# A change to a kernel

A Trainium2 kernel in raw Bass. Each change is traced through the code before it is run; then its result is given, and at the end why.

## The inputs

From the reference program:

~~~python
D_MODEL = 1024
BATCH = 1
SEQ = 512
DEPTH = 2
GRID_W = 64
CTX_LEN = 256
HEAD_DIM = 64
BLOCK = 128
EPS = 1e-6
ROPE_THETA = 10000.0
NEG_INF = -1e30
A_HEADS = 4
A_KV_HEADS = 2
WINDOW = 128
B_HEADS = 4
B_Q_RANK = 192
B_KV_RANK = 128
B_NOPE = 64
B_ROPE = 32
B_V = 64
C_HEADS = 4
C_QK = 32
C_V = 64
D_HEADS = 4
D_KV_HEADS = 2
N_EXPERTS = 16
CAPACITY_FACTOR = 2
D_EXPERT = 1024
A_COLS = A_HEADS * HEAD_DIM + 2 * A_KV_HEADS * HEAD_DIM
B_COLS = B_Q_RANK + B_KV_RANK + B_ROPE
C_COLS = 4 * C_HEADS * C_QK + C_HEADS * C_V
D_COLS = D_HEADS * HEAD_DIM + 2 * D_KV_HEADS * HEAD_DIM
IN_COLS = A_COLS + B_COLS + C_COLS + D_COLS
COL_SPLITS = (A_COLS, A_COLS + B_COLS, A_COLS + B_COLS + C_COLS)
MIX_WIDTH = A_HEADS * HEAD_DIM + B_HEADS * B_V + C_HEADS * C_V + D_HEADS * HEAD_DIM
kernel_name = "hybrid_parallel_heads_diffusion_block"
_drawn_inputs = setup_inputs
def setup_inputs(seed: int = 0) -> dict:
    key = jax.random.key(seed)
    ks = jax.random.split(key, 24)
    D, L = D_MODEL, DEPTH
    def nrm(i, shape, s):
        return jax.random.normal(ks[i], shape, jnp.float32) * s
    def gain(i, shape):
        return 1.0 + nrm(i, shape, 0.02)
    return {
        "x": nrm(0, (BATCH, SEQ, D), 1.0),
        "c": nrm(1, (BATCH, D), 1.0),
        "ctx": nrm(2, (BATCH, CTX_LEN, D), 1.0),
        "c_ctx": nrm(3, (D,), 1.0),
        "w_mod": nrm(4, (L, D, 6 * D), 0.5 * D ** -0.5),
        "b_mod": nrm(5, (L, 6 * D), 0.02),
        "g_attn": gain(6, (L, D)),
        "g_ffn": gain(7, (L, D)),
        "w_in": nrm(8, (L, D, IN_COLS), D ** -0.5),
        "a_sink": nrm(9, (L, A_HEADS), 0.5),
        "b_q_norm": gain(10, (L, B_Q_RANK)),
        "b_w_uq": nrm(11, (L, B_Q_RANK, B_HEADS * (B_NOPE + B_ROPE)), B_Q_RANK ** -0.5),
        "b_kv_norm": gain(12, (L, B_KV_RANK)),
        "b_w_ukv": nrm(13, (L, B_KV_RANK, B_HEADS * (B_NOPE + B_V)), B_KV_RANK ** -0.5),
        "c_lambda": nrm(14, (L, 4, C_QK), 0.1),
        "c_subln": gain(15, (L, C_V)),
        "d_q_norm": gain(16, (L, HEAD_DIM)),
        "d_k_norm": gain(17, (L, HEAD_DIM)),
        "w_out": nrm(18, (L, MIX_WIDTH, D), MIX_WIDTH ** -0.5),
        "w_router": nrm(19, (L, D, N_EXPERTS), D ** -0.5),
        "w_gate": nrm(20, (L, N_EXPERTS, D, D_EXPERT), D ** -0.5),
        "w_up": nrm(21, (L, N_EXPERTS, D, D_EXPERT), D ** -0.5),
        "w_down": nrm(22, (L, N_EXPERTS, D_EXPERT, D), D_EXPERT ** -0.5),
        "g_final": gain(23, (D,)),
    }
def setup_inputs(seed=0):
    import zlib
    import numpy as np
    out = dict(_drawn_inputs(seed))
    spreads = {}
    factors = {'g_attn': 8.0,
     'g_ffn': 5.832,
     'a_sink': 8.0,
     'b_q_norm': 8.0,
     'b_w_uq': 2.691,
     'b_kv_norm': 8.0,
     'c_lambda': 2.997,
     'c_subln': 8.0,
     'd_q_norm': 8.0,
     'd_k_norm': 8.0,
     'g_final': 2.905}
    for name, (base, spread) in spreads.items():
        noise = np.random.default_rng([zlib.crc32(name.encode()), seed]).standard_normal(out[name].shape)
        drawn = base * np.exp(spread * noise) if base else spread * noise
        out[name] = __import__('jax').numpy.asarray(drawn.astype(out[name].dtype))
    for name, factor in factors.items():
        out[name] = (out[name] * factor).astype(out[name].dtype)
    return out
~~~

## The kernel

This version passes the check below. Parts that the changes do not touch are left out, as marked.

~~~python
import math
from contextlib import ExitStack
import concourse.bass as bass
import numpy as np
from concourse import mybir
f32 = mybir.dt.float32
u32 = mybir.dt.uint32
ALU = mybir.AluOpType
ACT = mybir.ActivationFunctionType
AX = mybir.AxisListType
P = 128
D, L = 1024, 2
KD = D // P
CTX, LAT = 256, 512
TC, TL = CTX // P, LAT // P
TT = TC + TL
NTOK = CTX + LAT
# ... lines 18 to 25 left out
NE, FE = 16, 1024
CAP_L, CAP_C = 2 * LAT // NE, 2 * CTX // NE
QUAD = 4
# ... lines 29 to 33 left out
SLOTS = 20
# ... lines 35 to 56 left out
def attention_plan(tiles):
# ... lines 58 to 60 left out
    for s in range(n + LAG + 2):
# ... lines 62 to 71 left out
        mult = None
        if v is not None or s >= n:
            mult, waiting = waiting, v
        plan.append((s if s < n else None, v, mult, jobs, ready.get(s + 1)))
    last = len(tiles) - 1
# ... lines 77 to 99 left out
def jobs_of_quad(with_ctx):
    tiles = list(range(TT)) if with_ctx else list(range(TC, TT))
# ... lines 102 to 112 left out
def backbone_program(nc, A, out):
    ctx = ExitStack()
    with ctx:
        def sb(name, cols, dt=f32, rows=P):
            return ctx.enter_context(nc.sbuf_tensor(name, [rows, cols], dt))
        def sem(name):
            return ctx.enter_context(nc.semaphore(name))
        def view(tensor, p0, n, col, *dims):
            w = tensor.shape[1]
            return bass.AP(tensor, p0 * w + col, [[w, n], *[list(d) for d in dims]])
        X = sb("X", TT * D)
        ident = sb("ident", P)
        iota = sb("iota", LAT)
        mask = sb("mask", 2 * P)
        modrow = sb("modrow", L * 3 * 512)
        modcol = sb("modcol", L * 96)
        eff = sb("eff", L * 32)
        gtb = sb("gtb", 2 * D)
        rope = sb("rope", 3 * TL * 48)
        gD = sb("gD", L * 384)
        gC = sb("gC", L * 64)
        gcol = sb("gcol", L * 16)
        bgcol = sb("bgcol", L * 3)
# ... lines 136 to 142 stand in the diff
        scm = sb("scm", KD * 32)
        ss = sb("ss", 16)
        pw = sb("pw", 24)
        mx = sb("mx", 2 * SLOTS)
        nb = sb("nb", 2 * SLOTS)
        rs = sb("rs", 2 * SLOTS)
        rr = sb("rr", 2 * SLOTS)
        esk = sb("esk", 2 * 4)
        kk = sb("kk", 8)
        LI = sb("LI", 16)
        LG = sb("LG", 16)
        AR = 36864
        ar = sb("arena", AR)
# ... lines 156 to 166 left out
        KT, VV, QN = 0, 6144, 10752
        QNW = 1152
        MS1, MS2 = QN + 640, 5 * NTOK
        QN_AT = {"A": 0, "B": 256, "C1": 640, "D": 896}
        QT, WOUT, PB, OS = 17664, 23808, 32000, 22784
        PT = (32000 + 3072, 32000 + 3840, OS + 256)
        RING, SLOT = 0, 2048
        SW = (384, 256)
        RSTAGES = (2, 3)
        def places(l):
            at, p = RSTAGES[l] * QUAD * SLOT, {}
            for name, cols in (("XST", KD * SW[l]), ("HID", SW[l] // P * D), ("HIDT", KD * SW[l]), ("XG", SW[l] // P * D),
                               ("STL", 2 * LAT + (CTX if l == 0 else 0))):
                p[name] = at
                at += cols
            assert at <= 36864
# ... lines 183 to 189 stand in the diff
            p["n"], p["t0"] = n, (0 if l == 0 else TC)
            return p
        idx = sb("idx", 64, u32)
        LIU = sb("LIU", 12, u32)
        pwa, pwr = sb("pwa", 8), sb("pwr", 8)
        TMP = 36608
        tmp = ar[:, TMP:TMP + 256]
        psS = [ctx.enter_context(nc.psum_tensor(f"psS{i}", [P, 1024], f32)) for i in range(2)]
# ... lines 198 to 201 left out
        def bank(b, p0=0, n=P, col=0, w=512):
            t, c = BANKS[b]
            return t[p0:p0 + n, c + col:c + col + w]
        def bankv(b, p0, n, col, *dims):
            t, c = BANKS[b]
            return view(t, p0, n, c + col, *dims)
# ... lines 208 to 213 left out
        s_pin, s_pout = sem("pow_base_ready"), sem("pow_done")
        s_eff = sem("gains_ready")
        s_lamx = sem("lambda_exponents")
        s_fin0 = sem("final_squares")
        s_out = sem("out_stored")
        s_fin = sem("final_ready")
        s_xd = sem("rows_stored")
# ... lines 221 to 227 stand in the diff
        s_w = [sem(f"ring_slot{i}") for i in range(12)]
        def slot_filled(l, q, st, e):
            n = RSTAGES[l]
            base = 96 + 384 * l if st % n < 2 else 0
            return s_w[st % n * QUAD + e], q * (16 * 12 // n) + (base + 16 * (st // n + 1))
        block = ctx.enter_context(nc.Block())
        PLANS = [attention_plan(list(range(TT))), attention_plan(list(range(TC, TT)))]
        TILES = [list(range(TT)), list(range(TC, TT))]
        NCONST = 7 + 12 * L
        rows = nc.dram_tensor("normed_rows", (NTOK, D), f32).ap()
        FP = [places(l) for l in range(L)]
        gfin = ar[:, XN:XN + D]
        @block.sync
        def _(sp):
            def load(dst, src, s, columns=False):
                sp.dma_start(dst, src, allow_slow_non_contiguous=columns).then_inc(s, 16)
# ... lines 244 to 263 left out
            def mod_chunk(n):
# ... lines 265 to 274 left out
                else:
                    sp.wait_ge(s_mused, KD) if i == 1 else sp.wait_ge(Z[0]["ht"], 2 * TT)
# ... lines 277 to 290 left out
            for l in range(L):
# ... lines 292 to 296 left out
                for sec, (_, c0, _, nc_) in enumerate(SECTIONS):
# ... lines 298 to 303 left out
                    if sec >= 2:
                        sp.wait_ge(z["proj"], (sec - 1) * TT)
# ... lines 306 to 320 left out
                with sp.Fori(0, NQ) as q:
                    for st in range(12):
                        m, hf, kh = stage_of(st)
                        w = A[("w_gate", "w_up", "w_down")[m]][l]
                        sp.wait_ge(z["wused"], q * 12 + (st + 1))
                        for e in range(QUAD):
                            slot = st % RSTAGES[l] * QUAD + e
                            load(ar[:, RING + slot * SLOT:RING + (slot + 1) * SLOT].rearrange("p (k n) -> p k n", k=4),
                                 w[bass.ds(q * QUAD + e, 1), kh * 512:(kh + 1) * 512, hf * 512:(hf + 1) * 512]
                                 .rearrange("e (k p) n -> p (e k) n", p=P), s_w[slot])
            sp.wait_ge(Z[L - 1]["ffn_done"], L)
            F = FP[L - 1]
            load(gfin, A["g_final"].partition_broadcast(P), s_x)
            for t in range(TL):
                sp.wait_ge(s_fin, t + 1)
                load(out[0, t * P:(t + 1) * P, :], ar[:, FIN + t * D:FIN + (t + 1) * D], s_out)
            sp.wait_ge(s_out, 16 * TL)
        PBANKS = (2, 3)
# ... lines 339 to 344 stand in the diff
                nonlocal done
                base = done
                with pool.Fori(0, n) as i:
                    pool.wait_ge(s_pin, i + (base + 1))
                    nc.gpsimd.tensor_tensor(pw[:, 8:16], pw[:, 0:8], pw[:, 16:24], ALU.pow).then_inc(s_pout, 1)
                done += n
            for l in range(L):
                z = Z[l]
                powers(1 + 2 * TT)
# ... lines 354 to 356 left out
                nx, F = SW[l] // P, FP[l]
                pool.wait_ge(s_xd, 16 * (l * TT + len(TILES[l])))
                for q in range(NQ):
                    pool.wait_ge(z["want"], q + 1)
                    for i in range(nx):
                        c = 8 + q if i == 2 else 2 * q + i
                        nc.gpsimd.indirect_dma_start(
                            out=ar[:, F["XG"] + i * D:F["XG"] + (i + 1) * D], out_offset=None, in_=rows,
                            in_offset=bass.IndirectOffsetOnAxis(ap=LIU[:, c:c + 1], axis=0),
                            bounds_check=NTOK - 1).then_inc(z["xg"], 16)
            powers(1)
        @block.tensor
        def _(pe):
            def mm(o, lhsT, rhs, start=True, stop=True):
                return nc.tensor.matmul(o, lhsT, rhs, start=start, stop=stop)
            def tr(o, in_, n=P):
                return nc.tensor.transpose(o, in_, ident[0:n, 0:n])
# ... lines 374 to 395 left out
            for l in range(L):
# ... lines 397 to 414 left out
                pe.wait_ge(z["htev"], TT)
                pe.wait_ge(z["htevd"], TT)
                NB = PBANKS[l]
                for tau in range(NSTEP + 4):
# ... lines 419 to 440 left out
                    if 0 <= b < TT:
# ... lines 442 to 448 left out
                        tr(bank(5, col=256, w=P), ar[:, BN + 192:BN + 320]).then_inc(z["bt"], 1)
                    b = tau - 2
                    if 0 <= b < TT:
# ... lines 452 to 462 left out
                        mm(bank(7), ar[:, CKVT:CKVT + P], wukv[:, :]).then_inc(z["bs"], 1)
# ... lines 464 to 477 left out
                tiles, mj = TILES[l], 0
                def job(kind, i, r):
                    nonlocal mj
                    t = tiles[i]
                    if mj:
                        pe.wait_ge(z["me"], mj)
                    else:
                        pe.wait_ge(z["bsd"], TT)
                        pe.wait_ge(z["bsa"], TT)
# ... lines 487 to 493 left out
                    elif kind == "T":
                        pe.wait_ge(z["Cn"], i + 1)
# ... lines 496 to 498 left out
                    else:
                        if i == 0 and r == 0:
                            pe.wait_ge(z["wo"], 80 * (l + 1))
                        pe.wait_ge(z["Og"], 4 * (i + 1))
# ... lines 503 to 505 left out
                    last.then_inc(z["mj"], 1)
# ... lines 507 to 513 left out
                for s, v, pv, jobs, ahead in PLANS[l]:
                    if s is not None:
                        i, slot = divmod(s, SLOTS)
                        if s == 1:
                            pe.wait_ge(z["gtev"], 4)
                        if slot == 0:
                            pe.wait_ge(z["me"], 3 if i == 0 else 6 * i)
                        if s >= 2:
                            pe.wait_ge(z["P"], s - 1)
                        rows = 96 if 4 <= slot < 8 else P
# ... lines 524 to 527 left out
                        last.then_inc(z["S"], 1)
                    if v is not None:
                        i, u = divmod(v, TURNS)
                        s0 = i * SLOTS + LAST_SLOT[u]
                        pe.wait_ge(z["mixed"], v + 1)
                        if 8 <= u < 12:
                            s0 -= 1
                        if v:
                            pe.wait_ge(z["PTa"], v)
                            pe.wait_ge(z["PTd"], v)
# ... lines 538 to 540 left out
                        last.then_inc(z["T"], 1)
                    if pv is not None:
                        i, u = divmod(pv, TURNS)
                        pe.wait_ge(z["PTa"], pv + 1)
                        pe.wait_ge(z["PTd"], pv + 1)
                        kt = keys_of(tiles[i], LAST_SLOT[u])
                        if pv >= 4 and (u % 4 == 0 if 8 <= u < 12 else u % 4 == 1):
                            pe.wait_ge(z["Og"], i * 4 + u // 4)
                        if 8 <= u < 12:
# ... lines 550 to 552 left out
                            last.then_inc(z["O"], 1)
                        elif u % 2:
                            for n, k in enumerate(kt):
                                for h in range(2):
                                    a, b = PT[(pv - 1 + h) % 3] + n * P, VV + k * 768 + VCOL[u] + 64 * h
                                    last = mm(psO[64 * h:64 * h + 64, u % 4 // 2 * P:(u % 4 // 2 + 1) * P], ar[:, b:b + 64],
                                              ar[:, a:a + P], n == 0, n == len(kt) - 1)
                            last.then_inc(z["O"], 2)
                    for j in jobs:
                        job(*j)
                pe.wait_ge(z["me"], mj)
                pe.sem_inc(z["wused"], RSTAGES[l])
                F = FP[l]
                gates(5, "fht", (0, 1, 2, 3))
                pe.wait_ge(z["fhtev"], 4)
                tl = TILES[l]
# ... lines 569 to 581 stand in the diff
                for s in streams:
# ... lines 583 to 598 stand in the diff
                    pe.wait_ge(z["dup"], 2 * l + n + 1)
                    tr(bank(5 + n, 0, P, 0, 48), ar[0:48, F["DUP"] + n * P:F["DUP"] + n * P + P], 48).then_inc(z["dupT"], 1)
                wc = l == 0
                JL = jobs_of_quad(wc)
                NJ = len(JL)
                W = SW[l]
                NX = W // P
# ... lines 606 to 612 stand in the diff
                    kind, x = JL[n]
                    if n >= 2:
                        read(q, n - 2)
                    b = 6 + n % 2
                    if kind == "G":
                        for i in range(NX):
                            a = F["XG"] + i * D + x * P
                            last = tr(bank(b, col=i * P, w=P), ar[:, a:a + P])
                    elif kind == "H":
# ... lines 622 to 633 left out
                    last.then_inc(z["jp"], 1)
                def big(q, st):
# ... lines 636 to 638 left out
                    for pr in range(2):
                        for e in (2 * pr, 2 * pr + 1):
                            pe.wait_ge(*slot_filled(l, q, st, e))
                        for k, e in ((k, 2 * pr + j) for k in range(4) for j in range(2)):
                            a = src + (kh * 4 + k) * W + e * CAP_L
                            r = RING + (st % RSTAGES[l] * QUAD + e) * SLOT + k * 512
                            last = mm(bank(b0 + e // 2, 64 * (e % 2), 64), ar[:, a:a + CAP_L], ar[:, r:r + 512],
                                      kh == 0 and k == 0, kh == 1 and k == 3)
                    if wc:
                        for k in range(4):
                            for e in range(QUAD):
                                a = src + (kh * 4 + k) * W + 256 + e * CAP_C
                                r = RING + (st % RSTAGES[l] * QUAD + e) * SLOT + k * 512
                                last = mm(bank(b0 + 2, 32 * e, 32), ar[:, a:a + CAP_C], ar[:, r:r + 512],
                                          kh == 0 and k == 0, kh == 1 and k == 3)
# ... lines 654 to 669 stand in the diff
                    big(q, 2)
                    big(q, 3)
                    pe.wait_ge(z["silu"], q * 2 + 1)
                    big(q, 4)
                    big(q, 5)
                    pe.wait_ge(z["prod"], q * 2 + 1)
                    for n in range(4):
                        small(q, n)
                    big(q, 6)
                    big(q, 7)
                    pe.wait_ge(z["silu"], q * 2 + 2)
                    pe.wait_ge(z["jd"], q * ndve + 4)
                    big(q, 8)
                    pe.wait_ge(z["prod"], q * 2 + 2)
                    for n in range(4, 8):
                        small(q, n)
                    pe.wait_ge(z["jd"], q * ndve + 8)
                    big(q, 9)
                    if not final:
                        pe.wait_ge(z["xg"], q * (16 * NX) + 32 * NX)
# ... lines 690 to 692 left out
                        pe.sem_inc(z["want"], 1)
# ... lines 694 to 696 left out
                    pe.wait_ge(z["st"], q + 1)
# ... lines 698 to 705 left out
                def small_c(q, n):
# ... lines 707 to 715 left out
                    last.then_inc(z["jp"], 1)
# ... lines 717 to 720 left out
                pe.sem_inc(z["ffn_done"], 1)
        @block.scalar
        def _(act):
            def a_(o, i, f=ACT.Copy, **kw):
                return nc.scalar.activation(o, i, f, **kw)
            act.wait_ge(s_const, 16 * NCONST)
            a_(sc[:, :], sc[:, :], ACT.Silu).then_inc(s_silu, 1)
            act.wait_ge(s_lamx, 1)
            for l in range(L):
                a_(lam[:, l * 8 + 2:l * 8 + 4], lam[:, l * 8:l * 8 + 2], ACT.Exp).then_inc(s_lamx, 1)
            for l in range(L):
# ... lines 732 to 736 left out
                for t in range(TT):
                    if t:
                        act.wait_ge(z["sq"], t)
                    a_(ar[:, JUNK:JUNK + D], X[:, t * D:(t + 1) * D], ACT.Square, accum_out=ss[:, t:t + 1]).then_inc(z["sq"], 1)
# ... lines 741 to 751 left out
                for tau in range(NSTEP + 4):
                    if tau < NSTEP and uses_act(*STEPS[tau]):
# ... lines 754 to 759 left out
                        if name == "B":
                            if t:
                                act.wait_ge(z["bsq"], 2 * t if l == 0 else 2 * t - min(t, TC))
                            if not noq:
                                a_(ar[:, JUNK:JUNK + B_QR], bank(b, w=B_QR), ACT.Square, accum_out=ss[:, 6:7]).then_inc(z["bsq"], 1)
                            a_(ar[:, JUNK + 256:JUNK + 384], bank(b, col=B_QR, w=B_KVR), ACT.Square,
                               accum_out=ss[:, 7:8]).then_inc(z["bsq"], 1)
                            act.wait_ge(z["pdve"], t + 1)
                            act.sem_inc(z["pact"], 1)
                        elif name == "A":
# ... lines 770 to 778 left out
                            if t < TC:
                                act.wait_ge(z["pact"], int(ACT_DONE[tau]))
                                act.wait_ge(z["kn"], n)
                                act.sem_inc(z["kn"], 1)
                        elif name == "C1":
# ... lines 784 to 787 left out
                            a_(ar[:, KN + n % 2 * 384:KN + n % 2 * 384 + 256], bank(b, col=256, w=256)).then_inc(z["pact"], 1)
                            act.wait_ge(z["pact"], int(ACT_DONE[tau]))
                            act.wait_ge(z["kn"], n)
                            act.sem_inc(z["kn"], 1)
                        elif name == "C2":
                            a_(ar[:, v + 384:v + 640], bank(b, w=256)).then_inc(z["pact"], 1)
                        else:
# ... lines 795 to 798 left out
                            a_(ar[:, SQ + q0:SQ + 384], bank(b, col=q0, w=384 - q0), ACT.Square).then_inc(z["dsq"], 1)
                            act.wait_ge(z["dsq"], 2 * t + 1)
                            act.sem_inc(z["pact"], 1)
# ... lines 802 to 813 left out
                    if 0 <= b < TT:
# ... lines 815 to 819 left out
                        a_(view(ar, 0, P, VV + b * 768 + 128, (64, 4), (1, 64)), bankv(7, 0, P, 64, (128, 4), (1, 64))).then_inc(z["bsa"], 1)
# ... lines 821 to 834 left out
                tiles = TILES[l]
                mj = 0
                def job(kind, i, r):
# ... lines 838 to 842 left out
                    act.wait_ge(z["mj"], mj)
                    qt = QT + i % 2 * SLOTS * P
                    if kind == "T":
                        a = QN + t * QNW + 4 * P
                        last = a_(ar[:, a:a + 256], bank(7, w=256))
                    elif r == 1:
                        last = a_(ar[0:96, qt + 4 * P:qt + 8 * P], bank(7, 0, 96, 0, 512))
                    else:
                        s0 = 0 if r == 0 else 16
                        for j in range(2):
                            last = a_(view(ar, 64 * j, 64, qt + (s0 + j) * P, (2 * P, 2), (1, P)),
                                      bankv(7, 64 * j, 64, 0, (P, 2), (1, P)))
                        if r == 0:
                            for j in range(4):
# ... lines 857 to 862 stand in the diff
                for n, b in enumerate((4, 5, 6, 3)):
                    act.wait_ge(z["gt"], n + 1)
                    a_(gtb[:, n * 512:(n + 1) * 512], bank(b)).then_inc(z["gtev"], 1)
                for s, v, pv, jobs, ahead in PLANS[l]:
                    if v is not None:
                        i, u = divmod(v, TURNS)
                        act.wait_ge(z["T"], v + 1)
                        if v >= 3:
                            act.wait_ge(z["O"], v - 2)
                        w = min(len(keys_of(tiles[i], LAST_SLOT[u])), 4) * P
                        a = PT[v % 3]
                        a_(ar[:, a:a + w], psT[:, 0:w]).then_inc(z["PTa"], 1)
                    if s is not None:
                        i, slot = divmod(s, SLOTS)
                        par = i % 2 * SLOTS + slot
                        act.wait_ge(z["nb"], s + 1)
                        if s >= 4:
                            i4, s4 = divmod(s - 4, SLOTS)
                            u4 = next(u for u, x in enumerate(LAST_SLOT) if x >= s4)
                            act.wait_ge(z["T"], i4 * TURNS + u4 + 1)
                        n = len(keys_of(tiles[i], slot)) * P
                        a = PB + s % 4 * NTOK
                        if slot < 4:
                            a_(esk[:, i % 2 * 4 + slot:i % 2 * 4 + slot + 1], sink[:, l * 8 + slot:l * 8 + slot + 1], ACT.Exp,
# ... lines 887 to 916 stand in the diff
                act.wait_ge(z["pe_ex"], 2 * l + 1)
                c0 = tl[0] * NE
                a_(ar[:, F["PRB"] + c0:F["PRB"] + TT * NE], ar[:, F["PRB"] + c0:F["PRB"] + TT * NE], ACT.Exp).then_inc(z["pe_ex"], 1)
                wc = l == 0
                NJ = len(jobs_of_quad(wc))
                R = RSTAGES[l]
                def modulated(x, b):
                    a = F["XST"] + x * W
                    k = l * 32 + 16 + x
                    m = l * 96 + 48 + x
                    if wc:
                        a_(ar[:, a + 256:a + 384], bank(b, col=256, w=P), ACT.Identity, scale=eff[:, k + 8:k + 9],
                           bias=modcol[:, m + 8:m + 9])
                    a_(ar[:, a:a + 256], bank(b, w=256), ACT.Identity, scale=eff[:, k:k + 1],
                       bias=modcol[:, m:m + 1]).then_inc(z["ja"], 1)
                def gated(q, hf):
                    act.wait_ge(z["wused"], q * 12 + (R + 2 + 4 * hf))
                    for i in range(W // P):
# ... lines 935 to 943 stand in the diff
                    for x in range(KD):
                        act.wait_ge(z["jp"], q * NJ + (KD + x + 1))
                        modulated(x, 6 + x % 2)
                gated(NQ - 1, 0)
                gated(NQ - 1, 1)
            for t in range(TL):
                act.wait_ge(Z[L - 1]["ffn_done"], L)
                if t:
                    act.wait_ge(s_fin0, t)
                a_(ar[:, FJ:FJ + D], X[:, (TC + t) * D:(TC + t + 1) * D], ACT.Square, accum_out=ss[:, t:t + 1]).then_inc(s_fin0, 1)
        @block.vector
        def _(dve):
# ... lines 956 to 958 left out
            def link(ins):
                chain[0] += 1
                ins.then_inc(s_dve, 1)
                dve.wait_ge(s_dve, chain[0])
            def rsqrt_begin(sums, n, count):
                link(V.tensor_scalar(pw[:, 0:n], sums, 1.0 / count, EPS, ALU.mult, ALU.add))
                powers[0] += 1
                dve.sem_inc(s_pin, 1)
# ... lines 967 to 978 left out
            V.tensor_copy(view(scm, 0, P, 0, (1, 2), (32, KD)), view(sc, 0, P, 0, (KD, 2), (1, KD))).then_inc(s_scm, 1)
# ... lines 980 to 984 left out
            dve.sem_inc(s_lamx, 1)
# ... lines 986 to 993 left out
            def mod_rows(g):
                dve.wait_ge(s_bm, 16 * 8)
                dve.wait_ge(s_mused, KD * (g + 1))
                V.tensor_tensor(modrow[:, g * 512:(g + 1) * 512], modrow[:, g * 512:(g + 1) * 512], bank(2),
                                ALU.add).then_inc(s_mrow, 1)
            def mod_columns(g):
# ... lines 1000 to 1005 left out
                if r != 1:
# ... lines 1007 to 1011 left out
                    if f == 0:
                        dve.sem_inc(s_eff, 1)
# ... lines 1014 to 1023 left out
            for l in range(L):
                z = Z[l]
                dve.wait_ge(z["sq"], TT)
                rsqrt(ss[:, 0:TT], TT, D)
                for t in range(TT):
                    V.tensor_scalar(ar[:, XN + t * D:XN + (t + 1) * D], X[:, t * D:(t + 1) * D], pwr[:, t:t + 1], None,
                                    ALU.mult).then_inc(z["xn"], 1)
# ... lines 1031 to 1042 left out
                dve.wait_ge(z["ht"], 2 * TT)
                for tau in range(NSTEP + 4):
# ... lines 1045 to 1048 left out
                    if tau < NSTEP and uses_dve(*STEPS[tau]):
# ... lines 1050 to 1058 left out
                        if name == "B":
# ... lines 1060 to 1071 left out
                            dve.sem_inc(z["bn"], 1)
# ... lines 1073 to 1078 left out
                            dve.sem_inc(z["pdve"], 1)
                        else:
# ... lines 1081 to 1084 left out
                            if name == "D":
# ... lines 1086 to 1091 left out
                                dve.sem_inc(z["dsq"], 1)
# ... lines 1093 to 1116 left out
                            dve.sem_inc(z["pdve"], 1)
                            if n:
                                dve.wait_ge(z["kn"], n)
                            dve.sem_inc(z["kn"], 1)
                    b = tau - 2
                    if 0 <= b < TT:
# ... lines 1123 to 1138 left out
                        dve.sem_inc(z["bsd"], 1)
# ... lines 1140 to 1142 left out
                        dve.sem_inc(z["kn"], 1)
                tiles, mj = TILES[l], 0
                def job(kind, i, r):
# ... lines 1146 to 1148 left out
                    if kind == "O":
                        dve.wait_ge(z["mj"], mj)
# ... lines 1151 to 1153 left out
                        V.tensor_tensor(X[:, x:x + 512], X[:, x:x + 512], bank(7), ALU.add).then_inc(z["me"], 1)
                for r in range(3):
                    job("Q", 0, r)
                for s, v, pv, jobs, ahead in PLANS[l]:
                    if ahead is not None:
# ... lines 1159 to 1167 left out
                        if 8 <= u < 12:
# ... lines 1169 to 1171 left out
                            V.scalar_tensor_tensor(ar[:, a:a + n], ar[:, b:b + n], kk[:, 0:1], ar[:, a:a + n],
                                                   ALU.mult, ALU.add).then_inc(z["mixed"], 1)
                        else:
                            V.tensor_scalar(ar[:, b:b + n], ar[:, b:b + n], rr[:, p1:p1 + 1], None, ALU.mult).then_inc(z["mixed"], 1)
                    if s is not None:
                        i, slot = divmod(s, SLOTS)
# ... lines 1178 to 1180 left out
                        S = psS[s % 2]
                        dve.wait_ge(z["S"], s + 1)
# ... lines 1183 to 1192 left out
                        if slot < 4:
                            V.tensor_scalar(nb[:, par:par + 1], mx[:, par:par + 1], -SCALE[slot], sink[:, l * 8 + 4 + slot:l * 8 + 5 + slot],
                                            ALU.mult, ALU.min).then_inc(z["nb"], 1)
                        else:
                            V.tensor_scalar(nb[:, par:par + 1], mx[:, par:par + 1], -SCALE[slot], None, ALU.mult).then_inc(z["nb"], 1)
                    if v is not None:
                        i, u = divmod(v, TURNS)
                        dve.wait_ge(z["T"], v + 1)
                        if v >= 3:
                            dve.wait_ge(z["O"], v - 2)
                        w = len(keys_of(tiles[i], LAST_SLOT[u])) * P
                        a = PT[v % 3]
                        if w > 512:
                            V.tensor_copy(ar[:, a + 512:a + w], psT[:, 512:w]).then_inc(z["PTd"], 1)
                        else:
                            dve.sem_inc(z["PTd"], 1)
                    if pv is not None and pv % 4 == 3:
# ... lines 1210 to 1212 left out
                        dve.wait_ge(z["O"], pv + 1)
                        if g == 2:
                            if i:
                                dve.wait_ge(z["mj"], jobs_through_values(PLANS[l], i - 1))
                            link(V.reciprocal(view(rr, 0, P, p0 + 8, (2, 4)), view(rs, 0, P, p0 + 8, (2, 4))))
                            V.tensor_tensor(view(ar, 0, P, OS, (128, 2), (64, 2), (1, 64)),
                                            bankv(6, 0, P, 0, (256, 2), (192, 2), (1, 64)),
                                            view(rr, 0, P, p0 + 8, (4, 2), (2, 2), (0, 64)), ALU.mult).then_inc(z["Og"], 1)
                        else:
                            o = QN + tiles[i] * QNW + 2 * g * P
                            V.tensor_copy(ar[:, o:o + 256], bank(6, w=256)).then_inc(z["Og"], 1)
                        if g == 2:
                            dve.wait_ge(z["Og"], 4 * i + 3)
# ... lines 1226 to 1228 left out
                    if pv is not None and pv % TURNS == 12:
                        o = OS
                        rsqrt_end(4)
                        link(V.tensor_tensor(view(ar, 0, P, o, (64, 4), (1, 64)), view(ar, 0, P, o, (64, 4), (1, 64)),
                                             view(pwr, 0, P, 0, (1, 4), (0, 64)), ALU.mult))
                        link(V.tensor_tensor(view(ar, 0, P, o, (64, 4), (1, 64)), view(ar, 0, P, o, (64, 4), (1, 64)),
                                             view(gC, 0, P, l * 64, (0, 4), (1, 64)), ALU.mult))
                        dve.sem_inc(z["Cn"], 1)
                    for j in jobs:
                        job(*j)
# ... lines 1239 to 1261 stand in the diff
                dve.wait_ge(z["pe_ex"], 2 * l + 2)
                link(V.tensor_reduce(tmp[:, 8:8 + nt], pv3(PRB), AX.X, ALU.add))
                link(V.reciprocal(tmp[:, 16:16 + nt], tmp[:, 8:8 + nt]))
                V.tensor_tensor(pv3(PRB), pv3(PRB), bc3(16), ALU.mult).then_inc(z["prb"], 1)
# ... lines 1266 to 1300 stand in the diff
                NJ = len(JL)
                NX = SW[l] // P
                R = RSTAGES[l]
                ndve = NJ - KD
                STL, HID, HIDT = F["STL"], F["HID"], F["HIDT"]
                def selection(pairs, quads):
                    for pr in range(2):
                        last = V.tensor_scalar(ar[:, STL + pr * LAT:STL + (pr + 1) * LAT], iota[:, :], pairs(pr), None, ALU.is_equal)
                    if wc:
                        last = V.tensor_scalar(ar[:, STL + 2 * LAT:STL + 2 * LAT + CTX], iota[:, 0:CTX], quads, None, ALU.is_equal)
                    last.then_inc(z["st"], 1)
                def quad(q, final, col):
                    def small(n):
                        kind, x = JL[n]
                        b = 6 + n % 2
                        dve.wait_ge(z["jp"], q * NJ + (n + 1 - (KD if final and n >= 16 else 0)))
# ... lines 1317 to 1322 left out
                        ins.then_inc(z["jd"], 1)
                    for hf in range(2):
                        dve.wait_ge(z["wused"], q * 12 + (R + 4 + 4 * hf))
                        dve.wait_ge(z["silu"], q * 2 + (hf + 1))
# ... lines 1327 to 1329 left out
                        last.then_inc(z["prod"], 1)
                        for n in range(4):
                            small(4 * hf + n)
                    selection(lambda pr: col(LI, q * 2 + pr), col(LI, q + 8))
                    for hf in range(2):
                        dve.wait_ge(z["wused"], q * 12 + (R + 10 + 2 * hf))
                        for i in range(NX):
                            a = HID + i * D + hf * 512
                            g = (D if i == 2 else 0) + hf * 512
                            last = V.scalar_tensor_tensor(ar[:, a:a + 512], bank(3 * hf + i), col(LG, q + 8 if i == 2 else q * 2 + i),
                                                          gtb[:, g:g + 512], ALU.mult, ALU.mult)
                        last.then_inc(z["y"], 1)
                    for n in range(16, NJ):
# ... lines 1343 to 1348 stand in the diff
                dve.sem_inc(z["xready"], 1)
            dve.wait_ge(s_fin0, TL)
            rsqrt(ss[:, 0:TL], TL, D)
            dve.wait_ge(s_x, 16 * 5)
            for t in range(TL):
                V.scalar_tensor_tensor(ar[:, FIN + t * D:FIN + (t + 1) * D], X[:, (TC + t) * D:(TC + t + 1) * D],
                                       pwr[:, t:t + 1], gfin, ALU.mult, ALU.mult).then_inc(s_fin, 1)
# ... lines 1356 to 1358 left out
    col = np.arange(P)
    before = np.where(col[None, :] >= col[:, None], 0.0, NEG)
    after = np.where(col[None, :] <= col[:, None], 0.0, NEG)
# ... lines 1362 to 1393 left out
~~~

## The check

Each version is built for the chip and then run in the instruction-level simulator with its race detector on. The run must end, and the outputs must be finite and agree with the reference within bounds. A version can fail by a data race, a semaphore race, a deadlock, NaN or inf, wrong values, a read of memory that it has not written, or a refusal by the build. The simulator fills memory that was never written with NaN and refuses most reads of bytes that still belong to an earlier tile. The race detector takes semaphore waits and drains, with what follows from them, as order. Queue order serves between TensorE's matmuls and transposes, except in the row-tile case below; on another engine it does not order a compute instruction's write after an earlier compute instruction's read, whatever the distance. It also counts as data races, when nothing orders them, two engines on one PSUM bank and 32-partition quadrant, reads included; two matmuls from different row tiles of one tiling mode into one bank and quadrant; and two Pool instructions in which different Q7 cores both read or both write the same 16 partitions, the cores being counted from each operand's start partition. A wait on an engine's compute instruction covers its earlier compute instructions. Most reads of SBUF or PSUM bytes last written under another tensor's name are refused, padding included.

## Change 1, to the kernel above

~~~diff
--- before.py
+++ after.py
@@ -136,7 +136,7 @@
         sinkn = sb("sinkn", L * 4)
         sink = sb("sink", L * 8)
         lam = sb("lam", L * 8)
-        wrt = sb("wrt", L * KD * NE)
+        wrt = sb("wrt", L * KD * NE + NE)
         wuq = sb("wuq", 2 * 384)
         wukv = sb("wukv", 512)
         sc = sb("sc", 2 * KD)
@@ -183,7 +183,7 @@
             at = RSTAGES[l] * QUAD * SLOT
             n = NTOK if l == 0 else LAT
             for name, cols in (("XN2", n * KD), ("HT2", n * KD), ("AFF", LAT), ("VAL", 64), ("DUP", 2 * P), ("LGT", NTOK),
-                               ("PRB", TT * NE)):
+                               ("PRB", TT * NE), ("LG4", TT * NE)):
                 p[name] = at
                 at += cols
             assert at <= TMP
@@ -221,7 +221,7 @@
         def sems(l, names):
             return {n: sem(f"{n}_{l}") for n in names.split()}
         Z = [sems(l, "sq xn ht htev htevd gt gtev win0 win1 proj pact pdve dsq bsq bn bt btev bs bsa bsd kn kpe kt "
-                     "S nb P Cn mixed T PTa PTd O Og mj me fxn_sq fxn fht fhtev wused st jp ja jd silu prod y qd xg want gt0") for l in range(L)]
+                     "S nb P Cn mixed T PTa PTd O Og mj me fxn_sq fxn fht fhtev fhtevd wused st jp ja jg jd silu prod y qd xg want gt0") for l in range(L)]
         once = {n: sem(n) for n in "wb wo qz lg lgev lt pe_ex prb at dup dupT ffn_done xready".split()}
         for z in Z:
             z.update(once)
@@ -339,6 +339,7 @@
         POWS = [1 + 2 * TT + len(TILES[l]) + 1 for l in range(L)]
         @block.gpsimd
         def _(pool):
+            nc.gpsimd.memset(wrt[:, L * KD * NE:], 0.0)
             nc.gpsimd.memset(modrow[:, :], 0.0).then_inc(s_bm0, 1)
             done = 0
             def powers(n):
@@ -569,13 +570,18 @@
                 for n in range(len(tl) * 2):
                     t, g = tl[n // 2], n % 2
                     pe.wait_ge(z["fxn"], n // 2 + 1)
-                    if n >= 4:
-                        pe.wait_ge(z["fhtev"], n + 1)
+                    if 4 <= n < 8:
+                        pe.wait_ge(z["fhtev"], n - 3)
+                    elif n >= 8 and g == 0:
+                        pe.wait_ge(z["fhtev"], n // 2 + 1)
+                    elif n >= 8:
+                        pe.wait_ge(z["fhtevd"], n // 2 - 3)
                     for c in range(4):
                         a = F["XN2"] + (t - F["t0"]) * D + (4 * g + c) * P
-                        last = tr(bank(n % 4, col=c * P, w=P), ar[:, a:a + P])
+                        last = tr(bank((4 + n) % 8, col=c * P, w=P), ar[:, a:a + P])
                     last.then_inc(z["fht"], 1)
-                pe.wait_ge(z["fhtev"], 4 + 2 * len(tl))
+                pe.wait_ge(z["fhtev"], 4 + len(tl))
+                pe.wait_ge(z["fhtevd"], len(tl))
                 if l == 0:
                     pe.wait_ge(s_x, 16 * 4)
                 streams = [0, 1] if l == 0 else [0]
@@ -583,16 +589,16 @@
                     c0, n = ((CTX, LAT), (0, CTX))[s]
                     c0 -= F["t0"] * P
                     for k in range(KD):
-                        last = mm(bank(s, 0, NE, 0, n), wrt[:, l * P + k * NE:l * P + (k + 1) * NE],
-                                  ar[:, F["HT2"] + k * F["n"] + c0:F["HT2"] + k * F["n"] + c0 + n], k == 0, k == KD - 1)
+                        last = mm(bank(s, 32 * (k % 4), 32, 0, n), wrt[:, l * P + k * NE:l * P + k * NE + 32],
+                                  ar[:, F["HT2"] + k * F["n"] + c0:F["HT2"] + k * F["n"] + c0 + n], k < 4, k >= 4)
                 last.then_inc(z["lg"], 1)
                 pe.wait_ge(z["lgev"], l + 1)
                 for t in tl:
-                    last = tr(bank(2, col=t * NE, w=NE), ar[0:NE, F["LGT"] + t * P:F["LGT"] + (t + 1) * P], NE)
+                    last = tr(bank(2 + t // 4, col=t % 4 * P, w=P), ar[:, F["LGT"] + t * P:F["LGT"] + (t + 1) * P])
                 last.then_inc(z["lt"], 1)
                 pe.wait_ge(z["prb"], l + 1)
                 for t in tl:
-                    o = bank(3, 0, NE, (t - TC) * P, P) if t >= TC else bank(4, 0, NE, t * P, P)
+                    o = bank(0, 0, NE, (t - TC) * P, P) if t >= TC else bank(1, 0, NE, t * P, P)
                     last = tr(o, ar[:, F["PRB"] + t * NE:F["PRB"] + (t + 1) * NE])
                 last.then_inc(z["at"], 1)
                 for n in range(2):
@@ -606,7 +612,7 @@
                 nact, ndve = KD, NJ - KD
                 def read(q, n):
                     if JL[n][0] == "G":
-                        pe.wait_ge(z["ja"], q * nact + (n - KD + 1 + KD))
+                        pe.wait_ge(z["ja"], q * nact + (n - KD + 1 + KD // 2))
                     else:
                         pe.wait_ge(z["jd"], q * ndve + sum(k != "G" for k, _ in JL[:n + 1]))
                 def small(q, n):
@@ -654,16 +660,17 @@
                     last.then_inc(z["wused"], 1)
                 pe.wait_ge(z["xg"], 16 * NX)
                 for n in range(KD):
-                    if n >= 2:
-                        pe.wait_ge(z["ja"], n - 1)
+                    if n >= 4:
+                        pe.wait_ge(z[("ja", "jg")[n % 2]], n // 2 - 1)
                     for i in range(NX):
                         a = F["XG"] + i * D + n * P
-                        last = tr(bank(n % 2, col=i * P, w=P), ar[:, a:a + P])
+                        last = tr(bank(n % 4, col=i * P, w=P), ar[:, a:a + P])
                     last.then_inc(z["gt0"], 1)
-                pe.wait_ge(z["ja"], KD)
+                pe.wait_ge(z["ja"], KD // 2)
+                pe.wait_ge(z["jg"], KD // 2)
                 pe.sem_inc(z["want"], 1)
                 def quad(q, final):
-                    pe.wait_ge(z["ja"], q * nact + nact)
+                    pe.wait_ge(z["ja"], q * nact + KD // 2)
                     pe.wait_ge(z["qd"], q + 1)
                     big(q, 0)
                     big(q, 1)
@@ -857,6 +864,11 @@
                                 last = a_(view(ar, 32 * j, 32, qt + (8 + j) * P, (4 * P, 2), (1, P)),
                                           bankv(7, 32 * j, 32, 256, (P, 2), (1, P)))
                     last.then_inc(z["me"], 1)
+                def squares(i):
+                    act.wait_ge(z["me"], 6 * (i + 1))
+                    t = tiles[i]
+                    a = QN + t * QNW if i < len(tiles) - 1 else WOUT + 6 * D
+                    a_(ar[:, a:a + D], X[:, t * D:(t + 1) * D], ACT.Square, accum_out=ss[:, t:t + 1]).then_inc(z["fxn_sq"], 1)
                 act.wait_ge(z["qz"], l + 1)
                 for r in range(3):
                     job("Q", 0, r)
@@ -887,30 +899,24 @@
                                bias=nb[:, par:par + 1])
                         a_(ar[:, a:a + n], psS[s % 2][:, 0:n], ACT.Exp, bias=nb[:, par:par + 1], scale=SCALE[slot],
                            accum_out=rs[:, par:par + 1]).then_inc(z["P"], 1)
+                        if slot == 10 and i:
+                            squares(i - 1)
                     for j in jobs:
                         job(*j)
                 tl = TILES[l]
                 F, W = FP[l], SW[l]
-                for n, t in enumerate(tl):
-                    act.wait_ge(z["me"], 6 * len(tl))
-                    if n:
-                        act.wait_ge(z["fxn_sq"], n)
-                    a_(ar[:, F["HT2"]:F["HT2"] + D], X[:, t * D:(t + 1) * D], ACT.Square,
-                       accum_out=ss[:, t:t + 1]).then_inc(z["fxn_sq"], 1)
+                squares(len(tl) - 1)
                 for n in range(4):
                     act.wait_ge(z["fht"], n + 1)
                     a_(gtb[:, n * 512:(n + 1) * 512], bank(n)).then_inc(z["fhtev"], 1)
-                for n in range(len(tl) * 2):
-                    t, g = tl[n // 2], n % 2
-                    act.wait_ge(z["fht"], 4 + n + 1)
+                for n, t in enumerate(tl):
+                    act.wait_ge(z["fht"], 4 + 2 * n + 1)
                     s = 0 if t >= TC else 1
-                    if g == 0:
-                        x = F["XN2"] + (t - F["t0"]) * D
-                        act.dma_start(rows[t * P:(t + 1) * P, :], ar[:, x:x + D]).then_inc(s_xd, 16)
-                    for c in range(4):
-                        k = 4 * g + c
+                    x = F["XN2"] + (t - F["t0"]) * D
+                    act.dma_start(rows[t * P:(t + 1) * P, :], ar[:, x:x + D]).then_inc(s_xd, 16)
+                    for k in range(4):
                         h = F["HT2"] + k * F["n"] + (t - F["t0"]) * P
-                        last = a_(ar[:, h:h + P], bank(n % 4, col=c * P, w=P), ACT.Identity,
+                        last = a_(ar[:, h:h + P], bank((4 + 2 * n) % 8, col=k * P, w=P), ACT.Identity,
                                   scale=eff[:, l * 32 + 16 + s * 8 + k:l * 32 + 16 + s * 8 + k + 1],
                                   bias=modcol[:, l * 96 + 48 + s * 8 + k:l * 96 + 48 + s * 8 + k + 1])
                     last.then_inc(z["fhtev"], 1)
@@ -935,9 +941,9 @@
                         a = F["HID"] + i * D + hf * 512
                         last = a_(ar[:, a:a + 512], bank(i), ACT.Silu)
                     last.then_inc(z["silu"], 1)
-                for x in range(KD):
+                for x in range(0, KD, 2):
                     act.wait_ge(z["gt0"], x + 1)
-                    modulated(x, x % 2)
+                    modulated(x, x % 4)
                 with act.Fori(0, NQ - 1) as q:
                     gated(q, 0)
                     gated(q, 1)
@@ -1239,23 +1245,36 @@
                 tl = TILES[l]
                 t0 = tl[0]
                 F = FP[l]
-                PRB, AFF, VAL, DUP, LGT = (F[n] for n in ("PRB", "AFF", "VAL", "DUP", "LGT"))
+                PRB, AFF, VAL, DUP, LGT, LG4 = (F[n] for n in ("PRB", "AFF", "VAL", "DUP", "LGT", "LG4"))
                 dve.wait_ge(z["fxn_sq"], len(tl))
                 rsqrt(ss[:, t0:TT], len(tl), D)
                 for n, t in enumerate(tl):
                     V.tensor_scalar(ar[:, F["XN2"] + (t - t0) * D:F["XN2"] + (t - t0 + 1) * D], X[:, t * D:(t + 1) * D], pwr[:, n:n + 1], None,
                                     ALU.mult).then_inc(z["fxn"], 1)
+                for n, t in enumerate(tl):
+                    dve.wait_ge(z["fht"], 4 + 2 * n + 2)
+                    s = 0 if t >= TC else 1
+                    for k in range(4, 8):
+                        h = F["HT2"] + k * F["n"] + (t - t0) * P
+                        last = V.tensor_scalar(ar[:, h:h + P], bank((5 + 2 * n) % 8, col=(k - 4) * P, w=P),
+                                               eff[:, l * 32 + 16 + s * 8 + k:l * 32 + 16 + s * 8 + k + 1],
+                                               modcol[:, l * 96 + 48 + s * 8 + k:l * 96 + 48 + s * 8 + k + 1], ALU.mult, ALU.add)
+                    last.then_inc(z["fhtevd"], 1)
                 dve.wait_ge(z["lg"], l + 1)
                 if l == 0:
-                    V.tensor_copy(ar[0:NE, LGT:LGT + CTX], bank(1, 0, NE, 0, CTX))
-                V.tensor_copy(ar[0:NE, LGT + CTX:LGT + NTOK], bank(0, 0, NE, 0, LAT)).then_inc(z["lgev"], 1)
+                    V.tensor_copy(ar[:, LGT:LGT + CTX], bank(1, w=CTX))
+                V.tensor_copy(ar[:, LGT + CTX:LGT + NTOK], bank(0)).then_inc(z["lgev"], 1)
                 dve.wait_ge(z["lt"], l + 1)
                 nt = len(tl)
                 def pv3(a):
                     return view(ar, 0, P, a + t0 * NE, (NE, nt), (1, NE))
                 def bc3(c):
                     return view(ar, 0, P, TMP + c, (1, nt), (0, NE))
-                lt_ = bankv(2, 0, P, t0 * NE, (NE, nt), (1, NE))
+                V.tensor_reduce(view(ar, 0, P, LG4 + t0 * NE, (NE, TL - t0), (1, NE)), bankv(2, 0, P, t0 * P, (P, TL - t0), (1, NE), (32, 4)),
+                                AX.X, ALU.add)
+                link(V.tensor_reduce(view(ar, 0, P, LG4 + TL * NE, (NE, TT - TL), (1, NE)), bankv(3, 0, P, 0, (P, TT - TL), (1, NE), (32, 4)),
+                                     AX.X, ALU.add))
+                lt_ = view(ar, 0, P, LG4 + t0 * NE, (NE, nt), (1, NE))
                 link(V.tensor_reduce(tmp[:, 0:nt], lt_, AX.X, ALU.max))
                 link(V.tensor_tensor(pv3(PRB), lt_, bc3(0), ALU.subtract))
                 dve.sem_inc(z["pe_ex"], 1)
@@ -1266,35 +1285,36 @@
                 link(V.memset(ar[0:48, AFF:AFF + LAT], -1.0))
                 link(V.memset(ar[0:48, DUP:DUP + 2 * P], 0.0))
                 dve.wait_ge(z["at"], l + 1)
-                link(V.tensor_copy(ar[0:NE, AFF:AFF + LAT], bank(3, 0, NE, 0, LAT)))
+                link(V.tensor_copy(ar[0:NE, AFF:AFF + LAT], bank(0, 0, NE, 0, LAT)))
                 if l == 0:
-                    link(V.tensor_copy(ar[32:48, AFF:AFF + CTX], bank(4, 0, NE, 0, CTX)))
+                    link(V.tensor_copy(ar[32:48, AFF:AFF + CTX], bank(1, 0, NE, 0, CTX)))
                 for r in range(CAP_L // 8):
                     v8 = ar[0:48, VAL + 8 * r:VAL + 8 * r + 8]
                     link(V.max(v8, ar[0:48, AFF:AFF + LAT]))
                     link(V.max_index(idx[0:48, 8 * r:8 * r + 8], v8, ar[0:48, AFF:AFF + LAT]))
                     if r < CAP_L // 8 - 1:
                         link(V.match_replace(ar[0:48, AFF:AFF + LAT], v8, ar[0:48, AFF:AFF + LAT], -2.0))
-                for n in range(2):
+                for n, dst in enumerate((LI, LG)):
                     o = DUP + n * P
                     srcs = [idx[0:NE, :], idx[32:48, :]] if n == 0 else [ar[0:NE, VAL:VAL + 64], ar[32:48, VAL:VAL + 64]]
                     for j in range(2):
-                        link(V.tensor_copy(ar[0:NE, o + 64 * j:o + 64 * j + 64], srcs[0]))
+                        last = V.tensor_copy(ar[0:NE, o + 64 * j:o + 64 * j + 64], srcs[0])
                     if l == 0:
                         for j in range(4):
-                            link(V.tensor_copy(ar[32:48, o + 32 * j:o + 32 * j + 32], srcs[1][:, 0:32]))
-                    dve.sem_inc(z["dup"], 1)
-                for n, dst in enumerate((LI, LG)):
+                            last = V.tensor_copy(ar[32:48, o + 32 * j:o + 32 * j + 32], srcs[1][:, 0:32])
+                    last.then_inc(z["dup"], 1)
                     dve.wait_ge(z["dupT"], 2 * l + n + 1)
-                    for j in range(2):
-                        link(V.tensor_copy(view(dst, 64 * j, 64, 0, (1, 8)), bankv(5 + n, 64 * j, 64, j, (2, 8))))
                     if l == 0:
                         for j in range(4):
-                            link(V.tensor_copy(view(dst, 32 * j, 32, 8, (1, 4)), bankv(5 + n, 32 * j, 32, 32 + j, (4, 4))))
-                link(V.tensor_scalar(LIU[:, 0:8], LI[:, 0:8], float(CTX), None, ALU.add))
-                if l == 0:
-                    link(V.tensor_copy(LIU[:, 8:12], LI[:, 8:12]))
-                dve.sem_inc(z["want"], 1)
+                            last = V.tensor_copy(view(dst, 32 * j, 32, 8, (1, 4)), bankv(5 + n, 32 * j, 32, 32 + j, (4, 4)))
+                    for j in range(2):
+                        last = V.tensor_copy(view(dst, 64 * j, 64, 0, (1, 8)), bankv(5 + n, 64 * j, 64, j, (2, 8)))
+                    link(last)
+                    if n == 0:
+                        if l == 0:
+                            V.tensor_copy(LIU[:, 8:12], LI[:, 8:12])
+                        link(V.tensor_scalar(LIU[:, 0:8], LI[:, 0:8], float(CTX), None, ALU.add))
+                        dve.sem_inc(z["want"], 1)
                 dve.sem_inc(z["qd"], 1)
                 wc = l == 0
                 JL = jobs_of_quad(wc)
@@ -1343,6 +1363,14 @@
                         small(n)
                     dve.wait_ge(z["jd"], q * ndve + ndve)
                     dve.sem_inc(z["qd"], 1)
+                for x in range(1, KD, 2):
+                    dve.wait_ge(z["gt0"], x + 1)
+                    a, k, m = F["XST"] + x * SW[l], l * 32 + 16 + x, l * 96 + 48 + x
+                    if wc:
+                        V.tensor_scalar(ar[:, a + 256:a + 384], bank(x % 4, col=256, w=P), eff[:, k + 8:k + 9],
+                                        modcol[:, m + 8:m + 9], ALU.mult, ALU.add)
+                    V.tensor_scalar(ar[:, a:a + 256], bank(x % 4, w=256), eff[:, k:k + 1], modcol[:, m:m + 1],
+                                    ALU.mult, ALU.add).then_inc(z["jg"], 1)
                 with dve.Fori(0, NQ - 1) as q:
                     quad(q, False, lambda t, c: t[:, bass.ds(c, 1)])
                 quad(NQ - 1, True, lambda t, c: t[:, c:c + 1])
~~~

### Trace

1. The hunks, in order.
 - `wrt` grows to 272 columns.
 - `places` gains `LG4` (96 columns).
 - Semaphores `fhtevd` and `jg` are added.
 - Pool memsets wrt columns 256:272.
 - PE: the FFN transposes rotate over eight banks. Router matmuls use four column tiles. Logits are transposed as full 128 rows into banks 2/3, probabilities into banks 0/1. The first gather transposes use `n % 4`, and the `ja` offsets change.
 - ACT: `squares(i)` runs inside attention, ACT evacuates only even transposes, and `modulated` takes even x.
 - DVE: odd transposes, a four-way reduce of logits, an interleaved `dup`/`dupT` loop with an earlier `want`, and odd x of XST.

2. Space. The printed SBUF tensors sum to 55704 B through bgcol, then sinkn/sink/lam 160, wrt 1088, wuq 3072, wukv 2048, sc 64 and scm 1024. The small ones from ss to LG add 992, the arena 147456, and idx/LIU/pwa/pwr 368. The total is 211976 B against about 212,800, so about 800 B remain; growth is 64 B. Lines 156 to 166 are left out, so the total is nominal. Semaphores: 53 names x 2 + 13, plus 31 others, stay under the 256 on the core, of which some are reserved. LG4 ends at 30464 (l=0) and 34560 (l=1), below TMP 36608.

3. Is wrt written wherever it is read? For l=1, k=7 the slice is 240:272; 256:272 comes from the Pool memset. The later `s_pout` increments on Pool cover that memset; DVE waits for powers, and PE waits for `fxn`. For l=0, k=7 the slice 112:144 enters layer 1's weights. The only PE wait for them is `s_x >= 64`, which in both versions also serves l=1, so both layers' weights lie behind it. The load line is left out. Closed on the printed waits.

4. Router matmuls. k=0..3 start in quadrants 0..3 of bank s, and k=4..7 accumulate in the same quadrants. The Trainium skill's PSUM page says `first_mm` clears a bank times the quadrants written, so k=1's start does not touch quadrant 0. Every operand has 128 rows, so no row tiles differ. Row 32j+e holds experts e of k=j and k=j+4; rows 16..31 of each quadrant are finite extras. All 128 rows are written before `bank(0)` and `bank(1, w=CTX)` are copied.

5. Four-way sum. After the transpose, tile t lies at column t%4*128 of bank 2+t//4. The reduce over `(P, ..), (1, NE), (32, 4)` adds columns e, 32+e, 64+e and 96+e. At l=0 bank 2 gives 4 tiles and bank 3 gives 2; at l=1, t0=2 gives 2 and 2. Each output is at t*16. The second reduce is linked and covers the first. Values are right up to fp32 rounding.

6. Transpose rotation. n=0..3 go to banks 4..7. Their earlier readers are covered by `me`, `Og`, `PTa` and `PTd` waits in PE's attention loop. n=4..7 go to banks 0..3 behind `fhtev` 1..4. n=8 reuses bank 4: the reader is ACT tile 0, whose count is 5, and the wait is 8//2+1=5. n=9 reuses bank 5: DVE tile 0, count 1, wait 1. n=11: wait 2. The final waits are `4+len(tl)` and `len(tl)`. ACT reads bank (4+2n)%8 after fht 5+2n, DVE bank (5+2n)%8 after fht 6+2n. No bank is shared.

7. Can DVE's HT2 writes meet live data? Of attention's data, HT2 lies over the end of QT, OS, `PT[2]` and WOUT at l=0, and over WOUT, the start of PB and ACT's last junk at 29952:30976 at l=1. DVE passes `fxn_sq >= len(tl)` first, and fht follows PE's `me` wait. The rows DMA reads XN2; XST overwrites it only after gt0, which follows xg, which follows `s_xd`. Closed.

8. `squares(i-1)` at slot 10 of tile i waits `me >= 6*i`. For i=1 that is 6, which Q of tiles 0 and 1 alone can reach. Does ACT then read X tile 0 while DVE adds the O result? At this point ACT has also passed `nb >= s+1` with s=30. That DVE instruction follows every DVE job of plan steps before 30. The last turn of tile 0 comes from slot 19; P of slot s waits T of s-4, so T lags by less than four slots, and values follow one step later, near step 23. The O jobs become ready there. Their exact steps (lines 62 to 71 and 77 to 99) are left out. The me wait is weak, but nb covers O if it is queued before slot 10, which has about six steps of room.

9. The junk targets of squares. QN + t*1152 is 1024 wide, inside tile t's own area, and its last readers are the O matmuls, closed with step 8. The ring loads over QN follow PE's wait for all `me`; ACT's last T job increments after squares(last-1), so it is covered. The last square goes to 29952, past the l=1 ring end 24576, after all `me`. Its columns of WOUT are no longer read. Does ss[:, t] meet another user during attention? B uses 6 and 7, earlier. The C normalisation's sums are in lines 1226 to 1228, left out; no clash is shown.

10. The index loop. The DUP memset is linked, the copies hit disjoint bytes, and the last one increments `dup`. After dupT, LI is linked before LIU is computed, and LIU before `want`. Pool may now gather while DVE reads VAL: XG is 25600:28672 (l=0) and 30720:32768 (l=1), VAL is 29184 and 33280, DUP 29248 and 33344. Disjoint; HT2 under XG was last read before `lg`. LG is linked before `qd`.

11. Gather transposes. n=4 waits ja 1, n=5 jg 1, n=6 ja 2, n=7 jg 2, which match banks n%4. Banks 0/1 were last read by DVE before dup, banks 2/3 by the reduce. PE then waits both counts of 4. In quad q, job n=8+x produces ja = 4+8q+x+1, equal to the new `read` value; quad waits 8q+4. Nothing circular: DVE reaches its odd loop after `want` and `qd`, with no wait on PE beyond dupT and gt0.

12. New DVE `tensor_scalar` calls have one PSUM input and two fp32 pointer scalars, which is legal. eff and modcol have many linked waits between their writing and these reads. Removed `fxn_sq` waits guarded one shared junk buffer; the new targets differ.

13. The riskiest new access is ACT's read of X in `squares(i-1)`, closed by the wait on `nb` provided the hidden plan queues O by slot 9. Next are the hidden ss columns and the narrow SBUF margin. No printed line produces a failure, so the forecast is a pass.

Verdict before the run: it passes the check (chance of passing: 77 in 100).

### Result

The version passed the check.

## Why change 1 passed

A near version failed with a data race:

~~~text
RaceCondition: Single-core race (core 0)
WRITE(arena) without proper synchronization with prior op WRITE(arena) which is Activation instruction #882, but this WRITE is only synchronized with Activation instructions through #881. The current op is SDMA packets on HWDGE queue of SP (qSPDynamicHW) engines 0,1,2,3,4,5,6,7,8,9,10,11,12,13,14,15 (#315 on engine 0).
Prior Instruction I-9401 : ACT Activation wait:S[me_1]>=24 out=[dt.float32@arena_set+16512:[[36864, 128], [1, 1024]], dt.float32@ss_set+5:[[16, 128], [1, 1]]] in=[dt.float32@X_set+5120:[[6144, 128], [1, 1024]], 0, 1, 0] func=ActivationFunctionType.Square  update:S[fxn_sq_1]++1
[cut]
~~~

From that version to this one:

~~~diff
--- before.py
+++ after.py
@@ -867,5 +867,6 @@
                 def squares(i):
                     act.wait_ge(z["me"], 6 * (i + 1))
-                    a, t = QN + tiles[i] * QNW, tiles[i]
+                    t = tiles[i]
+                    a = QN + t * QNW if i < len(tiles) - 1 else WOUT + 6 * D
                     a_(ar[:, a:a + D], X[:, t * D:(t + 1) * D], ACT.Square, accum_out=ss[:, t:t + 1]).then_inc(z["fxn_sq"], 1)
                 act.wait_ge(z["qz"], l + 1)
~~~

The easiest place to break was the junk output of the last square, `squares(len(tl) - 1)`. It waits `me >= 6 * len(tl)`, and its only increment is `fxn_sq`. SP starts the ring loads on `wused`, which PE raises after `pe.wait_ge(z["me"], mj)`. That orders ACT only up to its last `me` job, not the square after it.

In layer 1 the ring covers arena columns 0:24576. The near version put tile 5's junk at 10752 + 5*1152 = 16512, up to 17536, inside the slot at 16384:18432. The message shows exactly this: `me_1>=24`, output `arena_set+16512`, synchronisation only through #881 while the square is #882, and an SP DMA as the later writer. The load is likely stage 2, e = 0; its address is not printed.

This version's line `a = QN + t * QNW if i < len(tiles) - 1 else WOUT + 6 * D` moves that junk to 29952:30976, past the ring. Waiting for all `me` ends the WOUT reads there, and `fxn_sq` holds DVE, and through `fxn` and `fht` the HT2 writers, behind it. Earlier squares stay in QN, covered by a later ACT `me` increment. The old kernel wrote its junk at `F["HT2"]`, also past the ring.

The deciding rule, that a wait on an engine's compute instruction covers it and that engine's earlier compute instructions but not its later ones, rests on the stated check; the message shows it applied.

On a chip. No chip run of this version is shown, and a pass in the simulator leaves that open.

The trace in hindsight. The forecast was right. Step 9 decided it: ring loads follow all `me`, the T job covers `squares(last-1)`, and the last square goes to 29952, past 24576. Step 13 nevertheless ranked the X read in step 8 as riskiest; the near version broke at step 9's place.

One clause of step 11 is false. Step 11 says "no wait on PE beyond dupT and gt0"; before its odd loop DVE also waits on `fht`, `lg`, `lt` and `at`. None closes a cycle, so the finding stands.

Step 8 rested on the left-out plan lines, with "about six steps" an estimate; steps 2, 3 and 9 also leaned on left-out lines. The pass settles, for the simulator, the order of the X read, the `ss` columns, the wrt load and the space.

To carry over. When an instruction is placed after the last increment that a DMA's release depends on, check that its output, junk included, lies outside what that DMA overwrites, separately for each layer's ring size.
